# A change to a kernel

A Trainium2 kernel in raw Bass. Each change is traced through the code before it is run; then its result is given, and at the end why.

## The inputs

From the reference program:

~~~python
D_MODEL = 1024
BATCH = 1
SEQ = 512
DEPTH = 2
N_A = DEPTH // 2
N_B = DEPTH - N_A
POOL_WINDOWS = (2, 4, 8, 16)
POOL_GROUP = D_MODEL // len(POOL_WINDOWS)
N_HEADS = 16
HEAD_DIM = 64
N_KV_GROUPS = 4
HEADS_PER_GROUP = N_HEADS // N_KV_GROUPS
CMP_STRIDE = 16
CMP_LEN = 2 * CMP_STRIDE
CMP_HIDDEN = 128
SLC_BLOCK = 64
N_SELECT = 16
WINDOW = 512
Q_BLOCK = 64
N_BRANCH = 3
ROPE_THETA = 500000.0
ROT_DIM = HEAD_DIM // 4
D_FF = 2816
CONV_W = 3
PLE_DIM = 256
EPS = 1e-6
NEG = -1e30
FORCE_SCORE = 1e4
N_Q_HEADS = 8
N_KV_HEADS = 2
GROUP = N_Q_HEADS // N_KV_HEADS
WINDOW_2 = 128
ATTN_BLOCK = WINDOW_2
Q_WIDTH = N_Q_HEADS * HEAD_DIM
KV_WIDTH = N_KV_HEADS * HEAD_DIM
NUM_BUCKETS = 32
MAX_DISTANCE = 128
CONV_CHANNELS = D_MODEL // 2
CONV_WIDTH = 31
EVEN_IN = Q_WIDTH + 2 * KV_WIDTH + 2 * CONV_CHANNELS
EVEN_CAT = Q_WIDTH + CONV_CHANNELS
LRU_WIDTH = D_MODEL
LRU_HEADS = 8
LRU_BLOCK = LRU_WIDTH // LRU_HEADS
LRU_CONV_WIDTH = 4
RG_LRU_C = 8.0
RMS_EPS = 1e-6
LN_EPS = 1e-5
def setup_inputs(seed=0):
    out = dict(first_inputs(seed))
    for name, value in second_inputs(seed + 1).items():
        if name != "x":
            out[name + "_2"] = value
    return out
def setup_inputs(seed=0):
    import zlib
    import numpy as np
    out = dict(_drawn_inputs(seed))
    spreads = {}
    factors = {'norm_kv': 4.431,
     'cmp_pos_k': 8.0,
     'ffn_conv_b': 2.669,
     'norm_ple': 5.079,
     'norm_ffn1_2': 4.685,
     'norm_mix_2': 3.375,
     'norm_ffn2_2': 5.568,
     'attn_sinks_2': 27.675,
     'conv_ln_g_2': 22.066,
     'conv_ln_b_2': 22.727,
     'gate_a_b_2': 47.764,
     'gate_x_b_2': 31.503,
     'norm_final_2': 22.041,
     'conv_b_b_2': 8.0,
     'lru_conv_b_2': 4.387,
     'rel_bias_2': 3.17}
    for name, (base, spread) in spreads.items():
        noise = np.random.default_rng([zlib.crc32(name.encode()), seed]).standard_normal(out[name].shape)
        drawn = base * np.exp(spread * noise) if base else spread * noise
        out[name] = jnp.asarray(drawn.astype(out[name].dtype))
    for name, factor in factors.items():
        out[name] = (out[name] * factor).astype(out[name].dtype)
    return out
~~~

## The kernel

This version passes the check below. Parts that the changes do not touch are left out, as marked.

~~~python
from contextlib import ExitStack
import concourse.bass as bass
import numpy as np
from concourse import mybir
F32 = mybir.dt.float32
F32R = mybir.dt.float32r
BF16 = mybir.dt.bfloat16
I32 = mybir.dt.int32
ALU = mybir.AluOpType
ACT = mybir.ActivationFunctionType
AX = mybir.AxisListType.X
P = 128
# ... lines 13 to 15 left out
ND = D // P
DFF = 2816
NF = DFF // P
# ... lines 19 to 31 left out
TAPS = 31
PAD = 3
CC = 4
# ... lines 35 to 54 left out
STAGES = [("pool", 1, 16, 8)]
# ... lines 56 to 64 left out
J0, TILES, SEGS_BEFORE = {}, [], [0]
for _name, _jobs, _tiles, _segs in STAGES:
    J0[_name] = len(TILES)
# ... lines 68 to 72 left out
SEG0 = {n: SEGS_BEFORE[J0[n]] for n, _, _, _ in STAGES}
# ... lines 74 to 97 left out
NEXT_PREP = {"pool": "up0", "down0": "ple0", "ple0": "kv", "wout0": "up1", "down1": "ple1", "ple1": "final1",
# ... lines 99 to 119 left out
TAPS_EACH, LN_AT = 7, (4, 6)
SCORE_AT = ((0, 0, P), (0, P, 2 * P), (1, 0, 2 * P), (1, 2 * P, 2 * P))
UNITS = 2 * NH
FIRST_TAPS, EIN_TAPS = 8, {1: 5, 2: 8, 3: 8, 4: 8, 5: 7}
TAP_STEPS = [(1, _t) for _t in range(FIRST_TAPS)]
# ... lines 125 to 128 left out
TAP_PLACE = {_s: _i for _i, _s in enumerate(TAP_STEPS)}
# ... lines 130 to 141 left out
def pairs(eng, n, body, peel=0):
    if n > 2:
        for i in range(peel):
            body(i)
        with eng.Fori(peel, n - 1) as i:
            body(i)
        body(n - 1)
    else:
        for i in range(n):
            body(i)
def build(nc, a, stop_after=None):
    with ExitStack() as ctx:
        def sb(name, shape, dt=F32, to=ctx):
            return to.enter_context(nc.sbuf_tensor(name, shape, dt))
        def sem(name):
            return ctx.enter_context(nc.semaphore(name))
# ... lines 158 to 179 left out
        ones = sb("ones", [P, P])
# ... lines 181 to 241 left out
        with ExitStack() as part:
# ... lines 243 to 258 left out
            cy = sb("cy", [P, CC, T], to=part)
# ... lines 260 to 275 left out
        bank = [ctx.enter_context(nc.psum_tensor(f"bank{i}", [P, T], F32)) for i in range(8)]
        STAT, CONV_A, CONV_G, MISC, LN = 4, 5, 6, 7, 7
# ... lines 278 to 284 left out
        seg_done = sem("seg_done")
# ... lines 286 to 323 left out
        glu_sig, glu_done, y_seed, y_tap, y_tap_first, y_made = (
            sem(n) for n in ("glu_sig", "glu_done", "y_seed", "y_tap", "y_tap_first", "y_made"))
        y_part = sem("y_part")
        part_of_tap = [tap_parts[:, i] for i in range(6)]
        v_turned = sem("v_turned")
        bias_hi, ident_kept, taps_made, zeroed = sem("bias_hi"), sem("ident_kept"), sem("taps_made"), sem("zeroed")
        k_kept, v_kept = sem("k_kept"), sem("v_kept")
        ln_mm, ln_vec, ln_sq, ln_act, ln_hi, ln_lo = (
            sem(n) for n in ("ln_mm", "ln_vec", "ln_sq", "ln_act", "ln_hi", "ln_lo"))
        r_seed, r_tap, rc_hi, rc_lo = (sem(n) for n in ("r_seed", "r_tap", "rc_hi", "rc_lo"))
        lam_vec, lam_act, lgate_done, g_sig = (sem(n) for n in ("lam_vec", "lam_act", "lgate_done", "g_sig"))
# ... lines 335 to 340 stand in the diff
        def input_of(n, k):
            return (g_hi[:, k], g_lo[:, k]) if n == 2 and k < EARLY else (h_hi[:, k], h_lo[:, k])
# ... lines 343 to 349 left out
        squares_of = (hid[:, 0], hid[:, 1], sq[:], silu_g[:])
        def col(name, m):
            at = VC[name] + m
            return vec[:, at:at + 1] if isinstance(at, int) else vec[:, bass.ds(at, 1)]
# ... lines 354 to 359 left out
        def _(sp):
# ... lines 361 to 402 left out
            for stage in enabled:
                if stage == "pool":
                    for half in range(2):
                        chunks = slice(half * ND // 2, (half + 1) * ND // 2)
                        sp.dma_start(x[:, chunks], a["x"][:, chunks]).then_inc(x_loaded[half], 16)
# ... lines 408 to 410 left out
                if stage in ("down0", "down1"):
                    l = int(stage[-1])
                    sp.wait_ge(hid_done, NF * (l + 1))
                    sp.dma_start(taps_in[:, :, PAD:], a["p"][l]).then_inc(p_loaded, 16)
                if stage == "ein":
                    sp.wait_ge(seg_done, SEG0["ein"])
# ... lines 417 to 437 left out
        def _(pe):
# ... lines 439 to 444 left out
            def stats(prep):
                n = PREP_OF[prep]
                if n == 0:
                    pe.wait_ge(const_set, 3)
                pe.wait_ge(sq_added, 9 * (n + 1))
                pe.matmul(bank[STAT][:], ones[:], sq_sum[:], start=True, stop=True).then_inc(stat_done, 1)
            def final_stats():
# ... lines 452 to 458 left out
                for t in range(NT):
                    mm = pe.matmul(bank[STAT][:, t:t + 1], sq[:, blocks[t]], ones[:, 0:1], start=False, stop=t == NT - 1,
                                   skip_group_check=True)
                mm.then_inc(stat_done, 1)
                for t in range(NT):
                    pe.wait_ge(fold_set, 3 + t + 1)
                    mm = pe.matmul(bank[CONV_A][:, blocks[t]], ones[:], hid[:, 0, blocks[t]], start=True, stop=True)
                mm.then_inc(stat_done, 1)
            def stats_of_both(stage):
                pe.wait_ge(fold_set, 2)
                pe.wait_ge(sq_added, 9 * (PREP_OF[stage] + 1))
                pe.matmul(bank[STAT][:], ones[:], sq_sum_two, start=True, stop=False)
                pe.matmul(bank[STAT][:], eps_ones[:], sq_sum[:], start=False, stop=True).then_inc(stat_done, 1)
                pe.matmul(bank[CONV_A][:], ones[:], sq_sum[:], start=True, stop=True).then_inc(stat_done, 1)
            def up(n):
                stage = f"up{n}"
                def body(i):
                    for u in range(2):
                        f, slot = 2 * i + u, (J0[stage] + u) % 2
                        pe.wait_ge(w_lo_done, J0[stage] + f + 1)
                        for g in range(2):
                            pe.wait_ge(acc_free, FREE0[stage] + 2 * f + g - 3)
                            for k in range(ND):
                                if u == 0 and g == 0:
# ... lines 483 to 490 stand in the diff
                stage, nxt = f"down{n}", NEXT_PREP[f"down{n}"]
                pe.wait_ge(acc_free, FREE0[stage] - 2)
                def body(i):
                    for u in range(4):
                        m, half, slot = 2 * i + u // 2, u % 2, (J0[stage] + u) % 2
                        pe.wait_ge(w_lo_done, J0[stage] + 4 * i + u + 1)
                        if half == 0:
                            pe.wait_ge(x_ready, x_before(nxt) + m - 1)
                        piece_by_piece = isinstance(i, int) and i == 0 and u == 1
                        if not piece_by_piece:
                            pe.wait_ge(act_lo_done, NF * n + HALF_F * (half + 1) + 1)
                        for k in range(HALF_F):
                            kk = half * HALF_F + k
                            if piece_by_piece:
                                pe.wait_ge(act_lo_done, NF * n + kk + 2)
                            mm = three(bank[u // 2][:], *tile_of(slot, k), act_hi[:, kk], act_lo[:, kk],
                                       kk == 0, kk == NF - 1)
                        mm.then_inc(seg_done, 1)
                pairs(pe, ND // 2, body, peel=1)
            def ple(l):
                stage = f"ple{l}"
                pe.wait_ge(x_ready, x_before(stage) + ND - 1)
                def body(i):
                    for u in range(2):
# ... lines 515 to 521 left out
                        mm.then_inc(seg_done, 1)
# ... lines 523 to 528 left out
                        mm.then_inc(seg_done, 1)
                pairs(pe, ND // 2, body, peel=1)
            def dense(stage, q, hi, lo, ready, base, residual=None, after=None, chunks=ND, banks=(0, 1, 2, 3)):
                j = J0[stage] + q
                pe.wait_ge(w_lo_done, j + 1)
                for g in range(2):
# ... lines 535 to 543 left out
                    mm.then_inc(seg_done, 1)
# ... lines 545 to 555 left out
            def pool():
# ... lines 557 to 571 left out
                def mix(m):
# ... lines 573 to 579 left out
                    mm.then_inc(seg_done, 1)
# ... lines 581 to 596 left out
            def attention_inputs():
# ... lines 598 to 605 left out
                for q in range(2):
                    j = J0["vproj"] + q
                    pe.wait_ge(w_lo_done, j + 1)
                    for kk in range(4):
                        k = 4 * q + kk
                        for t in range(NT):
# ... lines 612 to 617 left out
                            if k == ND - 1 or (k == 3 and t == NT - 1):
                                mm.then_inc(seg_done, 1)
# ... lines 620 to 626 left out
                mm.then_inc(seg_done, 1)
# ... lines 628 to 638 left out
                mm.then_inc(seg_done, 1)
# ... lines 640 to 763 left out
            def even():
# ... lines 765 to 772 left out
                def part_of(out, at):
                    for k in range(ND):
                        mm = three(out, *tile_of(j % 2, at + k), h_hi[:, k], h_lo[:, k], k == 0, k == ND - 1)
                    mm.then_inc(seg_done, 1)
# ... lines 777 to 786 left out
                def turn_values():
# ... lines 788 to 791 left out
                    mm.then_inc(v_turned, 1)
# ... lines 793 to 806 left out
                def turn(u, x):
# ... lines 808 to 813 left out
                    else:
                        pe.wait_ge(y_tap, MOVED_AT[1])
# ... lines 816 to 820 left out
                def pv(u, x):
                    r, half = u // 2, u % 2
                    if half == 0 and x == 0:
                        if r:
                            pe.wait_ge(o_lo_done, ND + r)
                        else:
                            pe.wait_ge(y_tap, MOVED_AT[2])
# ... lines 828 to 833 left out
                def taps(first, last):
                    for tap in range(first, min(last, PE_TAPS)):
                        if tap == 0:
                            pe.wait_ge(taps_made, 1)
                            pe.wait_ge(glu_zero, 1)
                            pe.wait_ge(glu_done, CC)
                        mm = pe.matmul(bank[MISC][:], tap_diag[:, tap], glu[:, CC - 1, tap:tap + T], start=tap == 0,
                                       stop=tap == PE_TAPS - 1)
                        if tap == PE_TAPS - 1:
# ... lines 843 to 856 stand in the diff
                    for n in chunks:
                        pe.wait_ge(w_lo_done, j + 1 + n // 2)
                        pe.wait_ge(exp_done, 5 * (E_UNITS - 1 + n // 2))
                        for k in ks:
                            if k >= CC:
                                pe.wait_ge(ln_lo, k - CC + 1)
                            else:
                                pe.wait_ge(o_lo_done, ND + k + 1)
                            mm = three(bank[n][:], *tile_of((j + n // 2) % 2, n % 2 * ND + k), e_hi[:, k], e_lo[:, k],
                                       k == 0, k == CC - 1)
                        if end:
                            mm.then_inc(seg_done, 1)
# ... lines 869 to 896 left out
            def even_output():
                for q in range(2, 4):
                    dense("wout1", q, e_hi, e_lo, o_lo_done, ND, residual="up3")
            def odd():
# ... lines 901 to 911 left out
                for q in range(2):
                    dense("rec", q, h_hi, h_lo, h_lo_done, H_COUNT["mixo"],
                          after=lambda n: stats("mixo") if n == 0 else None)
# ... lines 915 to 918 left out
                    dense("ogate", q, h_hi, h_lo, h_lo_done, H_COUNT["mixo"],
                          after=lambda n: lru_gates({0: 5, 2: 6, 3: 7}[n]) if n in (0, 2, 3) else None)
# ... lines 921 to 927 stand in the diff
                        for k in ks:
                            if k < 6:
# ... lines 930 to 934 left out
                        if ks[-1] == ND - 1:
                            mm.then_inc(seg_done, 1)
# ... lines 937 to 965 left out
        def _(act):
            def split_w(j, count=None, segs=None):
                if j >= n_jobs:
                    return
                act.wait_ge(w_loaded[j % 2], 16 * (j // 2 + 1) if count is None else count)
                if j >= 2:
                    act.wait_ge(seg_done, SEGS_BEFORE[j - 1] if segs is None else segs)
                n = TILES[j] * P
                act.activation(w_hi[j % 2][:, 0:n], w_raw[j % 2][:, 0:n], ACT.Copy).then_inc(w_hi_done, 1)
# ... lines 975 to 978 left out
            def root(prep):
                n = PREP_OF[prep]
                act.wait_ge(stat_done, n + 1)
                act.activation(rs[:], bank[STAT][:], ACT.Sqrt, bias=eps[:, 0:1], scale=1.0 / D).then_inc(root_done, 1)
# ... lines 983 to 994 left out
            def prepare(prep, m):
                if prep in GAIN:
# ... lines 997 to 1001 left out
                    if isinstance(m, int):
# ... lines 1003 to 1006 left out
            def conv_up(l):
                stage = f"up{l}"
                n0, j0, s0 = l * NF, J0[stage], SEG0[stage]
                split_w(j0 + (1 if l else 2))
                root(stage)
                def body(i):
                    for u in range(2):
                        f, j = 2 * i + u, j0 + u + 2
                        if l == 0 and isinstance(f, int) and f == 0:
                            pass
                        elif not isinstance(i, int):
                            split_w(j, 16 * (j // 2 + 1) + 16 * i, s0 + 2 * f + 2)
                        elif f < NF - 1:
                            split_w(j0 + f + 2)
                        act.wait_ge(hid_done, n0 + f)
                        for g in (1, 0):
                            wait_apart(acc_free, FREE0[stage] + 2 * f + 2)
# ... lines 1024 to 1029 stand in the diff
                        act.activation(act_hi[:, f], hid[:, u], ACT.Copy).then_inc(act_hi_done, 1)
                pairs(act, NF // 2, body, peel=1 - l)
            def glu_up(n):
                stage = f"up{n}"
                n0, j0, s0 = n * NF, J0[stage], SEG0[stage]
                def body(i):
                    for u in range(2):
                        f, j = 2 * i + u, j0 + u
                        if isinstance(i, int):
                            split_w(j0 + f + 1)
                            if f == 0 and n == 2:
                                roots_of_both()
                            elif f == 0:
                                root(stage)
# ... lines 1044 to 1050 left out
                pairs(act, NF // 2, body, peel=1)
            def down(n):
                stage, nxt = f"down{n}", NEXT_PREP[f"down{n}"]
                j0, s0 = J0[stage], SEG0[stage]
                def body(i):
# ... lines 1056 to 1067 stand in the diff
                act.activation(sq[:], x[:, m], ACT.Square).then_inc(sq_done, 1)
                act.wait_ge(sq_added, at + 2)
# ... lines 1070 to 1080 left out
            def ple(l):
                stage, nxt = f"ple{l}", NEXT_PREP[f"ple{l}"]
                j0, s0 = J0[stage], SEG0[stage]
# ... lines 1084 to 1086 left out
                split_w(j0 + 1)
                root(stage)
                split_w(j0 + 2)
                for m in range(ND):
                    u = m % 2
                    if l == 1 and m == ND - 1:
                        act.wait_ge(seg_done, s0 + 2 * m + 1)
# ... lines 1094 to 1098 left out
                    if l == 0:
                        act.wait_ge(x_ready, x_before(nxt) + m + 1)
                        act.activation(h2_hi[:, m], x[:, m], ACT.Copy, scale=col("kv", m)).then_inc(h2_hi_done, 1)
                        act.wait_ge(sq_added, 9 * PREP_OF[nxt] + m + 1)
# ... lines 1103 to 1107 left out
                    act.wait_ge(x_ready, x_before(nxt) + m + 1)
# ... lines 1109 to 1127 left out
            def pool():
# ... lines 1129 to 1131 left out
                def residual_hi(m):
                    act.wait_ge(seg_done, m // 2 * 2 + 2)
# ... lines 1134 to 1151 left out
            def attention_inputs():
# ... lines 1153 to 1168 left out
                for t in range(NT):
                    act.wait_ge(seg_done, SEG0["vproj"] + t + 2)
                    act.activation(vst[:, t, :, :, 0:HD], bank[t][:].rearrange("p (b g d) -> p b g d", b=2, g=NG), ACT.Copy,
                                   scale=rs_col[:, t:t + 1]).then_inc(v_hi_done, 1)
                act.wait_ge(seg_done, SEG0["gates"])
# ... lines 1174 to 1271 left out
                        compressed_hi(3)
# ... lines 1273 to 1282 stand in the diff
                        if tap == 0:
                            act.wait_ge(glu_zero, 1)
                        if tap >= 6:
# ... lines 1286 to 1295 stand in the diff
                        act.wait_ge(glu_done, c + 1)
# ... lines 1297 to 1302 stand in the diff
                for i in range(4):
                    act.wait_ge(flipped, i + 1)
                    act.activation(eb_hi[:, 2 * i:2 * i + 2].rearrange("p h s -> p (h s)"), bank[FLIP_BANKS[i]][:], ACT.Copy,
                                   scale=1.0 / QK_SCALE).then_inc(bias_hi, 1)
                split_w(J0["wout1"])
                act.wait_ge(zeroed, 2)
                act.wait_ge(v_turned, 1)
# ... lines 1310 to 1313 left out
                def exps(u):
                    st = estat[:, u % 2]
                    act.wait_ge(nmax_done, u + 1)
                    if u == 0:
                        act.wait_ge(y_tap_first, TAPS - 1)
# ... lines 1319 to 1331 left out
                def silu_of(c):
                    act.wait_ge(ln_vec, CC + 2 + c)
                    act.activation(cy[:, c], cy[:, c], ACT.Silu, bias=col("ln_b", c), scale=col("ln_g", c)).then_inc(ln_act, 1)
                def cast_of(c):
                    act.wait_ge(ln_act, 2 + c)
                    act.activation(e_hi[:, CC + c], cy[:, c], ACT.Copy).then_inc(ln_hi, 1)
# ... lines 1338 to 1340 left out
                for u in range(E_UNITS):
# ... lines 1342 to 1347 left out
                    if u == LN_AT[0] + 1:
                        for c in range(CC):
                            act.wait_ge(ln_vec, c + 1)
                            act.activation(squares_of[c], cy[:, c], ACT.Square).then_inc(ln_sq, 1)
# ... lines 1352 to 1354 left out
                act.activation(rs[:], bank[LN][:], ACT.Sqrt, bias=eps[:, 1:2], scale=1.0 / (CC * P)).then_inc(ln_act, 1)
# ... lines 1356 to 1364 left out
            def lam_exp():
                act.wait_ge(lam_vec, 1)
                act.activation(lt[:, 1], lt[:, 0], ACT.Exp, scale=-1.0).then_inc(lam_act, 1)
            def odd():
# ... lines 1369 to 1448 left out
                split_w(J0["wout2"])
# ... lines 1450 to 1454 left out
                split_w(J0["wout2"] + 1)
# ... lines 1456 to 1460 left out
            for stage in enabled:
# ... lines 1462 to 1464 left out
                elif stage in ("up0", "up1"):
                    conv_up(int(stage[2:]))
# ... lines 1467 to 1474 stand in the diff
                elif stage == "kproj":
                    attention_inputs()
# ... lines 1477 to 1480 left out
                elif stage in ("wout0", "wout1", "wout2"):
                    residual(stage)
                elif stage == "ein":
# ... lines 1484 to 1487 left out
        def _(dve):
            def split_w(j, count=None):
                if j >= n_jobs:
                    return
                dve.wait_ge(w_hi_done, j + 1 if count is None else count)
                n = TILES[j] * P
                dve.tensor_tensor(w_lo[j % 2][:, 0:n], w_raw[j % 2][:, 0:n], w_hi[j % 2][:, 0:n].bitcast(F32),
                                  ALU.subtract).then_inc(w_lo_done, 1)
            def norm_factors(prep):
                n = PREP_OF[prep]
                dve.wait_ge(root_done, n + 1)
                dve.reciprocal(rs[:], rs[:]).then_inc(rs_done, 1)
                dve.wait_ge(rs_done, n + 1)
            def split_x(prep, m):
                dve.wait_ge(h_hi_done, H_COUNT[prep] + m + 1)
                dve.scalar_tensor_tensor(out=h_lo[:, m], in0=x[:, m], scalar=col(GAIN[prep], m),
                                         in1=h_hi[:, m].bitcast(F32), op0=ALU.mult, op1=ALU.subtract).then_inc(h_lo_done, 1)
            def add_to_x(prep, m, acc, factor):
                dve.scalar_tensor_tensor(out=x[:, m], in0=acc, scalar=factor, in1=x[:, m], op0=ALU.mult,
                                         op1=ALU.add).then_inc(x_ready, 1)
                dve.wait_ge(x_ready, x_before(prep) + m + 1)
            def start():
                dve.memset(ones[:], 1.0).then_inc(const_set, 1)
# ... lines 1511 to 1527 left out
            def pool():
# ... lines 1529 to 1533 left out
                def residual(m):
                    dve.wait_ge(x_loaded[m // (ND // 2)], 16)
                    dve.wait_ge(seg_done, m + 1)
# ... lines 1537 to 1561 left out
            def conv_up(l):
                stage = f"up{l}"
                n0, j0, s0 = l * NF, J0[stage], SEG0[stage]
# ... lines 1565 to 1568 left out
                def body(i):
                    for u in range(2):
                        f = 2 * i + u
                        for g in range(2):
                            dve.wait_ge(seg_done, s0 + 2 * f + g + 1)
# ... lines 1574 to 1576 left out
                        for n, (tap, g) in enumerate(((1, 1), (1, 0), (0, 1), (0, 0))):
# ... lines 1578 to 1582 left out
                            dve.scalar_tensor_tensor(out=acc, in0=taps_in[:, g, PAD - back:PAD - back + T],
                                                     scalar=col(f"conv{l}_{tap}", g * NF + f), in1=acc,
                                                     op0=ALU.mult, op1=ALU.add).then_inc(tapped, 1)
# ... lines 1586 to 1591 left out
            def glu_up(n):
                stage = f"up{n}"
                n0, j0, s0 = n * NF, J0[stage], SEG0[stage]
                def body(i):
                    for u in range(2):
# ... lines 1597 to 1603 left out
                        dve.wait_ge(seg_done, s0 + 2 * f + 1)
                        dve.tensor_tensor(taps_in[:, u, PAD:], bank[2 * u][:], rs[:], ALU.mult).then_inc(acc_free, 1)
                        dve.wait_ge(seg_done, s0 + 2 * f + 2)
# ... lines 1607 to 1614 left out
            def down(n):
                stage, nxt = f"down{n}", NEXT_PREP[f"down{n}"]
                j0, s0 = J0[stage], SEG0[stage]
                factor = 1.0 if n < 2 else 0.5
                def body(i):
                    for u in range(4):
                        q = 4 * i + u
                        split_w(j0 + u + 1 if not isinstance(i, int) else j0 + q + 1, j0 + q + 2)
                        if u % 2 == 1:
                            m = 2 * i + u // 2
                            dve.wait_ge(seg_done, s0 + q + 1)
# ... lines 1626 to 1650 left out
            def ple(l):
                stage, nxt = f"ple{l}", NEXT_PREP[f"ple{l}"]
                j0, s0 = J0[stage], SEG0[stage]
# ... lines 1654 to 1666 left out
                for m in range(ND):
                    u = m % 2
                    dve.wait_ge(seg_done, s0 + 2 * m + 1)
                    dve.tensor_tensor(ple_t[:, u], bank[2 * u][:], rs[:], ALU.mult).then_inc(acc_free, 1)
                    dve.wait_ge(seg_done, s0 + 2 * m + 2)
# ... lines 1672 to 1689 left out
            def angles(part):
# ... lines 1691 to 1698 left out
                if part == 3:
                    dve.wait_ge(trig_step, 3)
                    dve.tensor_scalar(ang[0][:], ang[1][:], 1.0 / TWO_PI, MAGIC, ALU.mult, ALU.add).then_inc(trig_step, 1)
                    dve.wait_ge(trig_step, 4)
                    dve.tensor_scalar(ang[0][:], ang[0][:], -MAGIC, None, ALU.add).then_inc(trig_step, 1)
                for i, c in enumerate((C1, C2, C3)):
                    if part == 4 + i // 2:
                        dve.wait_ge(trig_step, 5 + i)
                        dve.scalar_tensor_tensor(out=ang[2 if i == 2 else 1][:], in0=ang[0][:], scalar=-c, in1=ang[1][:],
                                                 op0=ALU.mult, op1=ALU.add).then_inc(trig_step, 1)
# ... lines 1709 to 1713 left out
                if part == 7:
                    dve.wait_ge(trig_step, 10)
                    dve.scalar_tensor_tensor(out=ang[3][:], in0=ang[2][:], scalar=np.pi / 2, in1=ang[0][:], op0=ALU.add,
                                             op1=ALU.add).then_inc(trig_step, 1)
# ... lines 1718 to 1727 left out
            def rope_end(r, out):
# ... lines 1729 to 1746 left out
                else:
                    dve.tensor_tensor(out, t, c, ALU.add).then_inc(roped, 1)
# ... lines 1749 to 1762 left out
            def attention_inputs():
# ... lines 1764 to 1771 left out
                for q in range(4):
                    for n in (2 * q, 2 * q + 1):
                        dve.wait_ge(seg_done, SEG0["kproj"] + n + 1)
# ... lines 1775 to 1796 left out
                for t in range(NT):
                    dve.wait_ge(seg_done, SEG0["vproj"] + t + 2)
# ... lines 1799 to 1803 left out
                dve.wait_ge(seg_done, SEG0["gates"] + 1)
# ... lines 1805 to 1809 left out
                dve.wait_ge(seg_done, SEG0["gates"] + 2)
# ... lines 1811 to 1820 left out
                for n in range(2 * 4):
                    if n % 2 == 0 and n:
                        split_w(J0["qproj"] + n // 2 + 1)
                    dve.wait_ge(seg_done, SEG0["qproj"] + n + 1)
# ... lines 1825 to 1917 left out
            def keep_lo(u, x):
                n = 3 * u + x
                at, span, spare = n % SLOTS * T, use_span(x), 1 - J0["wout0"] % 2
# ... lines 1921 to 1923 left out
            def add_halves(s):
# ... lines 1925 to 1928 left out
                dve.tensor_tensor(o_f[c % 2][half * HD:(half + 1) * HD], bank[6 + s % 2][0:HD], e4[0:HD, s % 2], ALU.add)\
                    .then_inc(o_sum, 1)
# ... lines 1931 to 1942 stand in the diff
                dve.reciprocal(rs[:, NT:2 * NT], rs[:, 0:NT]).then_inc(rs_done, 1)
                dve.wait_ge(rs_done, n + 1)
                dve.wait_ge(act_lo_done, 6 * NF)
# ... lines 1946 to 1952 left out
            def even():
                tapped_now = 0
                def conv_taps(count):
                    nonlocal tapped_now
                    count = min(count, len(TAP_STEPS) - tapped_now)
                    for i in range(tapped_now, tapped_now + count):
                        c, tap = TAP_STEPS[i]
                        if (c, tap - 1) in TAP_PLACE:
                            dve.wait_ge(y_tap, TAP_PLACE[c, tap - 1] + 1)
                        else:
                            dve.wait_ge(glu_zero, 1)
                            dve.wait_ge(glu_done, c + 1)
                            dve.wait_ge(y_seed, c + 1)
                        if tap == TAPS - 1:
                            dve.wait_ge(y_made, 1)
                            dve.tensor_tensor(cy[:, c], cy[:, c], bank[MISC][:], ALU.add).then_inc(y_tap, 1)
                            continue
                        held = c in ACC_BANKS and i < MOVED_AT[c]
                        acc = bank[ACC_BANKS[c]][:] if held else cy[:, c]
                        out = acc if held and i < MOVED_AT[c] - 1 else cy[:, c]
                        dve.scalar_tensor_tensor(out=out, in0=glu[:, c, tap:tap + T], scalar=col("cb_w", tap * CC + c),
# ... lines 1974 to 1983 stand in the diff
                        to = eq[:, n - 8] if n >= 8 else hid[:, c % 2] if n % 2 == 0 else taps_in[:, c % 2, PAD:]
                        dve.tensor_tensor(to, bank[n % 4][:], rs[:], ALU.mult).then_inc(acc_free, 1)
                    if q < 4:
                        dve.wait_ge(glu_sig, q + 1)
                        dve.tensor_tensor(glu[:, q, TAPS - 1:], hid[:, q % 2], taps_in[:, q % 2, PAD:], ALU.mult)\
                            .then_inc(glu_done, 1)
                    if q == 4:
                        dve.wait_ge(e_loaded, 16 * 5)
                        dve.wait_ge(diag_mm, 1)
# ... lines 1993 to 1999 stand in the diff
                    rows = slice(half * HD, (half + 1) * HD)
# ... lines 2001 to 2009 left out
                conv_taps(6)
                dve.wait_ge(seg_done, SEG0["einv"] + 2)
                dve.tensor_tensor(hid[:, 0], bank[4][:], rs[:], ALU.mult).then_inc(acc_free, 1)
                split_w(J0["wout1"])
# ... lines 2014 to 2022 left out
                def factor(u):
# ... lines 2024 to 2027 left out
                    dve.tensor_tensor(st[:, 2], st[:, 2], st[:, 0], ALU.add).then_inc(fac_done, 1)
# ... lines 2029 to 2034 left out
                for u in range(E_UNITS):
# ... lines 2036 to 2040 left out
                    if u == LN_AT[0] + 1:
                        dve.wait_ge(ln_mm, 1)
                        for c in range(CC):
                            dve.scalar_tensor_tensor(out=cy[:, c], in0=bank[LN][:], scalar=-1.0 / (CC * P), in1=cy[:, c],
                                                     op0=ALU.mult, op1=ALU.add).then_inc(ln_vec, 1)
# ... lines 2046 to 2052 left out
                dve.wait_ge(ln_vec, CC + 1)
                for c in range(CC):
                    dve.tensor_tensor(cy[:, c], cy[:, c], rs[:], ALU.mult).then_inc(ln_vec, 1)
                for c in range(CC):
                    dve.wait_ge(ln_hi, c + 1)
                    dve.tensor_tensor(e_lo[:, CC + c], cy[:, c], e_hi[:, CC + c].bitcast(F32), ALU.subtract).then_inc(ln_lo, 1)
                keep_o(3)
            def lam_factors():
                lam = vec[:, VC["lam"]:VC["lam"] + ND]
                count = 0
                def step(ins):
                    nonlocal count
                    ins.then_inc(lam_vec, 1)
                    count += 1
                    dve.wait_ge(lam_vec, count)
                step(dve.scalar_tensor_tensor(out=lt[:, 0], in0=lam, scalar=-1.0, in1=lam, op0=ALU.mult, op1=ALU.max))
                dve.wait_ge(lam_act, 1)
                step(dve.tensor_scalar(lt[:, 2], lt[:, 1], 2.0, None, ALU.add))
                step(dve.reciprocal(lt[:, 2], lt[:, 2]))
                step(dve.tensor_tensor(lt[:, 3], lt[:, 1], lt[:, 2], ALU.mult))
                step(dve.tensor_tensor(lt[:, 4], lt[:, 3], lt[:, 3], ALU.mult))
                step(dve.tensor_scalar(lt[:, 5], lt[:, 4], 1.0 / 17, None, ALU.mult))
                for d in (15, 13, 11, 9, 7, 5, 3):
                    step(dve.scalar_tensor_tensor(out=lt[:, 5], in0=lt[:, 5], scalar=1.0 / d, in1=lt[:, 4], op0=ALU.add,
                                                  op1=ALU.mult))
                step(dve.scalar_tensor_tensor(out=lt[:, 5], in0=lt[:, 5], scalar=1.0, in1=lt[:, 3], op0=ALU.add, op1=ALU.mult))
                step(dve.tensor_scalar(lt[:, 2], lam, -1.0, 0.0, ALU.mult, ALU.max))
                step(dve.scalar_tensor_tensor(out=lt[:, 0], in0=lt[:, 5], scalar=2.0, in1=lt[:, 2], op0=ALU.mult, op1=ALU.add))
                step(dve.tensor_scalar(sp4[:], lt[:, 0], 4.0, None, ALU.mult))
                step(dve.tensor_scalar(sp8[:], lt[:, 0], -8.0, None, ALU.mult))
                assert count == LAM_STEPS
            def odd():
# ... lines 2085 to 2089 left out
                def evict(c):
                    dve.wait_ge(seg_done, SEG0["rec"] + c + 1)
# ... lines 2092 to 2094 left out
                def conv(c):
                    src = taps_in[:, c % 2]
                    dve.wait_ge(r_seed, c + 1)
                    for i, tap in enumerate((2, 1, 0)):
                        if i:
                            dve.wait_ge(r_tap, 3 * c + i)
                        dve.scalar_tensor_tensor(out=rc[:, c], in0=src[:, tap:tap + T], scalar=col("lru_w", tap * ND + c),
                                                 in1=rc[:, c], op0=ALU.mult, op1=ALU.add).then_inc(r_tap, 1)
                def scan(c):
# ... lines 2104 to 2107 left out
                    dve.tensor_tensor_scan(rc[:, c], expv[:, c % 4], ri[:, c], 0.0, ALU.mult, ALU.add).then_inc(l_scan, 1)
                def gate_in(c):
                    dve.wait_ge(seg_done, SEG0["ogate"] + c + 1)
# ... lines 2111 to 2165 left out
                split_w(J0["wout2"])
# ... lines 2167 to 2170 left out
                split_w(J0["wout2"] + 1)
# ... lines 2172 to 2177 left out
            for stage in enabled:
# ... lines 2179 to 2181 left out
                elif stage in ("up0", "up1"):
                    conv_up(int(stage[2:]))
# ... lines 2184 to 2191 stand in the diff
                elif stage == "kproj":
                    attention_inputs()
# ... lines 2194 to 2197 left out
                elif stage in ("wout0", "wout1", "wout2"):
                    residual(stage)
                elif stage == "ein":
# ... lines 2201 to 2204 left out
        def _(pool):
# ... lines 2206 to 2210 left out
            def add(prep, m):
# ... lines 2212 to 2219 left out
                pool.tensor_tensor(sq_sum[:], sq_sum[:], square, ALU.add).then_inc(sq_added, 1)
# ... lines 2221 to 2224 left out
            def squares_of_both():
# ... lines 2226 to 2228 left out
                for m in range(ND):
# ... lines 2230 to 2233 left out
                    pool.tensor_tensor(sq_sum[:], sq_sum[:], sq[:], ALU.add).then_inc(sq_added, 1)
                    pool.wait_ge(sq_done, done + 2 * m + 2)
                    pool.wait_ge(sq_added, added + 2 * m + 2)
                    pool.tensor_tensor(sq_sum_two, sq_sum_two, silu_g[:], ALU.add).then_inc(sq_added, 1)
            def split_hidden(n):
                def body(i):
                    for u in range(2):
                        f = 2 * i + u
                        pool.wait_ge(act_hi_done, NF * n + f + 1)
# ... lines 2243 to 2305 left out
            def even():
                pool.wait_ge(h_lo_done, H_COUNT["mixe"] + 1)
                pool.memset(kz[:], 0.0).then_inc(zeroed, 1)
                pool.memset(vz[:], 0.0).then_inc(zeroed, 1)
                at = VC["cb_w"] + CC - 1
                taps = vec[:, at:at + CC * (PE_TAPS - 1) + 1:CC].unsqueeze(2).broadcast_to([P, PE_TAPS, P])
# ... lines 2312 to 2316 left out
                for tap in range(TAPS - 1):
                    pool.wait_ge(y_part, tap + 1)
                    if tap:
                        pool.wait_ge(y_tap_first, tap)
                    pool.tensor_tensor(cy[:, 0], cy[:, 0], part_of_tap[tap % 6], ALU.add).then_inc(y_tap_first, 1)
                for u in range(E_UNITS):
                    pool.wait_ge(fac_done, 2 * u + 2)
# ... lines 2324 to 2329 stand in the diff
                    pool.wait_ge(rc_hi, c + 1)
                    pool.tensor_tensor(r_lo[:, c], rc[:, c], r_hi[:, c].bitcast(F32), ALU.subtract).then_inc(rc_lo, 1)
# ... lines 2332 to 2522 left out
~~~

## The check

Each version is built for the chip and then run in the instruction-level simulator with its race detector on. The run must end, and the outputs must be finite and agree with the reference within bounds. A version can fail by a data race, a semaphore race, a deadlock, NaN or inf, wrong values, a read of memory that it has not written, or a refusal by the build. The simulator fills memory that was never written with NaN and refuses most reads of bytes that still belong to an earlier tile.

## Change 1, to the kernel above

~~~diff
--- before.py
+++ after.py
@@ -335,6 +335,7 @@
         l_exp, l_tanh, l_sqrt, l_in, l_mul, l_ri, l_scan = (
             sem(n) for n in ("l_exp", "l_tanh", "l_sqrt", "l_in", "l_mul", "l_ri", "l_scan"))
         y_lo_v = sem("y_lo_v")
+        ln_add = sem("ln_add")
         gel_done, y_done, y_hi, y_lo, e_norm, glu_zero = (sem(n) for n in ("gel_done", "y_done", "y_hi", "y_lo", "e_norm", "glu_zero"))
         out_ready, stored = sem("out_ready"), sem("stored")
         fold_set, sq_sum_two = sem("fold_set"), hid[:, 1]
@@ -483,8 +484,10 @@
                                     pe.wait_ge(h_lo_done, H_COUNT[stage] + k + 1)
                                 mm = three(bank[2 * u + g][:], *tile_of(slot, g * ND + k), *input_of(n, k),
                                            k == 0, k == ND - 1)
+                                if n == 0 and isinstance(i, int) and (i, u, g, k) == (0, 1, 1, 4):
+                                    stats(stage)
                             mm.then_inc(seg_done, 1)
-                            if isinstance(i, int) and i == 0 and 2 * f + g == {0: 2, 2: 1}.get(n, 0):
+                            if n and isinstance(i, int) and i == 0 and 2 * f + g == {2: 1}.get(n, 0):
                                 (stats_of_both if n == 2 else stats)(stage)
                 pairs(pe, NF // 2, body, peel=1)
             def down(n):
@@ -843,14 +846,14 @@
                             mm.then_inc(y_made, 1)
                 def layer_sums(i):
                     if i == 0:
-                        pe.wait_ge(y_tap_first, TAPS - 1)
+                        pe.wait_ge(ln_add, 2)
+                        pe.matmul(bank[LN][:], ones[:], squares_of[0], start=True, stop=False)
                         pe.wait_ge(y_tap, len(TAP_STEPS))
+                        mm = pe.matmul(bank[LN][:], ones[:], cy[:, CC - 1], start=False, stop=True)
                     else:
                         pe.wait_ge(ln_vec, CC)
-                    for c in range(CC):
-                        if i:
-                            pe.wait_ge(ln_sq, c + 1)
-                        mm = pe.matmul(bank[LN][:], ones[:], (cy[:, c], squares_of[c])[i], start=c == 0, stop=c == CC - 1)
+                        pe.wait_ge(ln_add, 2 + CC - 1)
+                        mm = pe.matmul(bank[LN][:], ones[:], squares_of[0], start=True, stop=True)
                     mm.then_inc(ln_mm, 1)
                 def output(chunks, ks, end=False):
                     j = J0["wout1"]
@@ -921,7 +924,8 @@
             def odd_output():
                 stage = "wout2"
                 j = J0[stage]
-                for chunks, ks in (((0, 1), (0, 1, 2, 3)), ((0, 1), (4, 5)), ((2, 3), range(6)), ((0, 1), (6, 7)), ((2, 3), (6, 7))):
+                for chunks, ks in (((0, 1), (0, 1, 2, 3)), ((0, 1), (4, 5)), ((2, 3), (0, 1, 2, 3)), ((0, 1), (6, 7)),
+                                    ((2, 3), (4, 5, 6, 7))):
                     for n in chunks:
                         pe.wait_ge(w_lo_done, j + 1 + n // 2)
                         pe.wait_ge(acc_free, FREE0["ogate"] + ND - 2 + n // 2 * 2)
@@ -1024,6 +1028,8 @@
                             act.activation(bank[CONV_A + g][:], taps_in[:, g, PAD:], ACT.Identity,
                                            bias=col(f"conv{l}_b", g * NF + f), scale=col(f"conv{l}_2", g * NF + f))\
                                 .then_inc(seeded, 1)
+                        if isinstance(i, int) and f == NF - 1:
+                            split_w(j0 + f + 2)
                         act.wait_ge(tapped, 4 * (n0 + f) + 3)
                         act.activation(silu_g[:], bank[CONV_G][:], ACT.Silu).then_inc(silu_done, 1)
                         wait_apart(hid_done, n0 + f + 1)
@@ -1056,12 +1062,13 @@
                     for u in range(4):
                         q, j = 4 * i + u, j0 + u
                         if isinstance(i, int):
-                            split_w(j0 + q + 1)
+                            if q or n >= 2:
+                                split_w(j0 + q + 1)
                         else:
                             split_w(j + 1, 16 * ((j + 1) // 2 + 1) + 32 * i, s0 + q)
                         if u % 2 == 1:
                             prepare(nxt, 2 * i + u // 2)
-                pairs(act, ND // 2, body)
+                pairs(act, ND // 2, body, peel=1 if n < 2 else 0)
             def squares_of_both(m):
                 at = 9 * PREP_OF["final1"] + 2 * m
                 act.wait_ge(sq_added, at + 1)
@@ -1273,10 +1280,14 @@
             def residual(stage):
                 nxt = NEXT_PREP[stage]
                 for q in range(4):
-                    if (stage, q) not in (("wout1", 0), ("wout2", 0)):
+                    if stage == "wout0" or q >= 2:
                         split_w(J0[stage] + q + 1)
+                    elif q == 0:
+                        split_w(J0[stage] + 2)
                     for g in range(2):
                         prepare(nxt, 2 * q + g)
+                    if (stage, q) == ("wout1", 1):
+                        lam_exp()
             def even():
                 def first_products(start, end):
                     for tap in range(start, end):
@@ -1286,10 +1297,11 @@
                             act.wait_ge(y_tap_first, tap - 5)
                         act.activation(part_of_tap[tap % 6], glu[:, 0, tap:tap + T], ACT.Copy, scale=col("cb_w", tap * CC))\
                             .then_inc(y_part, 1)
+                split_w(J0["ein"] + 1)
+                root("mixe")
                 for c in range(6):
-                    split_w(J0["ein"] + c + 1)
-                    if c == 0:
-                        root("mixe")
+                    if c == 5:
+                        split_w(J0["ein"] + 6)
                     if c < 4:
                         act.wait_ge(acc_free, FREE0["ein"] + 2 * c + 2)
                         act.activation(taps_in[:, c % 2, PAD:], taps_in[:, c % 2, PAD:], ACT.Sigmoid).then_inc(glu_sig, 1)
@@ -1297,6 +1309,7 @@
                         to = bank[ACC_BANKS[c]][:] if c in ACC_BANKS else cy[:, c]
                         act.activation(to, glu[:, c, TAPS - 1:], ACT.Identity, bias=col("cb_b", c),
                                        scale=col("cb_w", (TAPS - 1) * CC + c)).then_inc(y_seed, 1)
+                        split_w(J0["ein"] + c + 2)
                     if c >= 1:
                         first_products(6 * (c - 1), 6 * c)
                 act.activation(ident_r[:], ident[:], ACT.Copy).then_inc(ident_kept, 1)
@@ -1467,8 +1480,6 @@
                 elif stage.startswith("up"):
                     glu_up(int(stage[2:]))
                 elif stage.startswith("down"):
-                    if stage == "down4":
-                        lam_exp()
                     down(int(stage[4:]))
                 elif stage.startswith("ple"):
                     ple(int(stage[3:]))
@@ -1931,12 +1942,22 @@
             def residual(stage):
                 nxt = NEXT_PREP[stage]
                 for q in range(4):
-                    if (stage, q) not in (("wout1", 0), ("wout2", 0)):
+                    if stage == "wout0" or q >= 2:
                         split_w(J0[stage] + q + 1)
+                    elif q == 0:
+                        for m in range(2):
+                            dve.wait_ge(seg_done, SEG0[stage] + m + 1)
+                            add_to_x(nxt, m, bank[m][:], 1.0)
+                        split_w(J0[stage] + 2)
+                        split_x(nxt, 0)
+                        split_x(nxt, 1)
+                        continue
                     for m in (2 * q, 2 * q + 1):
                         dve.wait_ge(seg_done, SEG0[stage] + m + 1)
                         add_to_x(nxt, m, bank[m % 4][:], 1.0)
                         split_x(nxt, m)
+                    if (stage, q) == ("wout1", 1):
+                        lam_factors()
             def final():
                 n = PREP_OF["final2"]
                 dve.wait_ge(root_done, n + 1)
@@ -1974,10 +1995,11 @@
                                                  in1=acc, op0=ALU.mult, op1=ALU.add).then_inc(y_tap, 1)
                     tapped_now += count
                 dve.memset(glu[:, :, 0:TAPS - 1], 0.0).then_inc(glu_zero, 1)
+                split_w(J0["ein"] + 1)
+                norm_factors("mixe")
                 for q in range(6):
-                    split_w(J0["ein"] + q + 1)
-                    if q == 0:
-                        norm_factors("mixe")
+                    if q == 5:
+                        split_w(J0["ein"] + 6)
                     for n in (2 * q, 2 * q + 1):
                         dve.wait_ge(seg_done, SEG0["ein"] + n + 1)
                         c = n // 2
@@ -1993,7 +2015,11 @@
                         dve.tensor_tensor(diag[:], bank[MISC][0:8, 0:BLOCK_F + 1], outside[:], ALU.add).then_inc(diag_vec, 1)
                         dve.tensor_scalar(nsinks[:], sinks[:], -1.0, None, ALU.mult).then_inc(diag_vec, 1)
                     if q in EIN_TAPS:
-                        conv_taps(EIN_TAPS[q])
+                        conv_taps(min(5, EIN_TAPS[q]))
+                    if q < 4:
+                        split_w(J0["ein"] + q + 2)
+                    if q in EIN_TAPS:
+                        conv_taps(EIN_TAPS[q] - min(5, EIN_TAPS[q]))
                 dve.wait_ge(zeroed, 1)
                 dve.wait_ge(seg_done, SEG0["einv"] + 1)
                 for half in range(2):
@@ -2184,8 +2210,6 @@
                 elif stage.startswith("up"):
                     glu_up(int(stage[2:]))
                 elif stage.startswith("down"):
-                    if stage == "down4":
-                        lam_factors()
                     down(int(stage[4:]))
                 elif stage.startswith("ple"):
                     ple(int(stage[3:]))
@@ -2324,6 +2348,19 @@
                     for t in range(NT):
                         e = eprobs[u % 3][:, t, P if t == 0 else 0:]
                         pool.tensor_scalar(e, e, estat[:, u % 2, 3, t:t + 1], 1.0, ALU.mult, ALU.mult).then_inc(e_norm, 1)
+                    if u == 2:
+                        pool.wait_ge(y_tap_first, TAPS - 1)
+                        pool.wait_ge(v_turned, 1)
+                        pool.wait_ge(y_tap, TAP_PLACE[1, TAPS - 2] + 1)
+                        pool.tensor_tensor(squares_of[0], cy[:, 0], cy[:, 1], ALU.add).then_inc(ln_add, 1)
+                        pool.wait_ge(y_tap, TAP_PLACE[2, TAPS - 2] + 1)
+                        pool.wait_ge(ln_add, 1)
+                        pool.tensor_tensor(squares_of[0], squares_of[0], cy[:, 2], ALU.add).then_inc(ln_add, 1)
+                    if u == LN_AT[0] + 1:
+                        for c in range(1, CC):
+                            pool.wait_ge(ln_sq, c + 1)
+                            pool.wait_ge(ln_add, 1 + c)
+                            pool.tensor_tensor(squares_of[0], squares_of[0], squares_of[c], ALU.add).then_inc(ln_add, 1)
                 pool.wait_ge(ln_mm, 2)
             def odd():
                 def lo_of_rec(c):
~~~

### Trace

1. The diff, in order.
 - New semaphore `ln_add`.
 - PE `up`: for n = 0 the `stats` call (bank 4) moves inside the k loop at (0,1,1,4).
 - PE `layer_sums`: the four-matmul sums become two matmuls (i = 0) or one (i = 1) into bank[LN], reading `squares_of[0]` = hid[:, 0].
 - PE `odd_output`: chunks 2 and 3 take k 0-3, then 4-7.
 - ACT `conv_up`: extra `split_w(j0 + NF + 1)` at f = 21. ACT `down`: the q = 0 split is dropped and one trip is peeled for n < 2.
 - ACT and DVE `residual`: job J0+2 is split at q = 0 for wout1 and wout2; DVE does both adds first; the lam work moves here from down4.
 - ACT and DVE `even`: the splits of jobs 2-5 move later in their trips; taps are cut into 5 plus the rest.
 - Pool `even`: running sums into hid[:, 0] at u = 2 and u = 5, incrementing `ln_add`.

2. `up0` stats. With f = 1, g = 1 the acc_free wait is FREE0 + 2 + 1 - 3 = FREE0, so no eviction of this stage is needed before `stats`. The next trip, f = 2, g = 0, waits FREE0 + 1, which DVE can give once `rs` exists. Bank 4 is not the open accumulation bank (2*1+1 = 3), so start=True there clears other bits only. For n = 1 and n = 3 up, `.get(n, 0)` still gives 0, and for n = 2 it gives 1. This placement is sound.

3. Job count of up into down. NF = 22, so f = 20 splits j0+22 (down's first job) and f = 21 now splits j0+23, down's second. That split waits for SEGS_BEFORE[j0+22], all segments of up. At this point ACT has already waited acc_free FREE0 + 2*21 + 2, so f = 21 is evicted. PE can finish up without this split. In `down`, q = 0 skips it when n < 2; q = 1 splits down's j0+2 with SEGS_BEFORE = s0+1. The symbolic trip i = 1, u = 0 waits s0+4. Each job is split once, and the DVE order is unchanged. Closed.

4. `residual`. For wout1 and wout2 the old sequence was q = 1, 2, 3 → J0+2, J0+3, J0+4. The new one is q = 0, 2, 3 → the same jobs. ACT waits SEGS_BEFORE[J0+1] before overwriting w_hi; DVE has waited for both segments of q = 0, and `w_hi_done` after that. ACT then runs `prepare(nxt, 0)`, for which x_ready already comes from the two adds placed before the DVE split. No cycle.

5. Lam work. Could ACT and DVE block one another at q = 1? DVE does `split_x(nxt, 3)`, which needs ACT's prepare 3; ACT then waits `lam_vec` 1, DVE's first step; DVE waits `lam_act` 1. It progresses. Whether `lt`, `sp4` or `sp8` share bytes with tensors live at wout1 depends on allocations left out.

6. `even` splits. ACT: J+1, then J+2..J+5 in c = 0..3, then J+6 at c = 5. DVE: the same order. At c = 0 ACT splits J+2 after `glu_done` 1, and DVE reaches its half after making glu[0]. At c = 1 DVE runs five taps needing `y_seed` 2, which ACT signals before its split of J+3. At q = 2 the tap split is 5 + 3 and `y_seed` 3 again precedes the ACT split. At q = 4 no split falls due, and 5 + 3 = 8 taps. No cycle appears.

7. `odd_output`. Chunks (0,1) take 0-3, 4-5, 6-7; (2,3) take 0-3 and 4-7. Every k is covered once, and `ks[-1] == ND - 1` is met for all four chunks, in order 0, 1, 2, 3. The per-k waits are left out, except that the `k < 6` branch is by k and not by group.

8. Pool sums, counts. u = 2: ln_add goes 0→1→2, with a wait ≥ 1 between. u = 5: c = 1, 2, 3 wait 2, 3, 4 and leave 5; PE waits 2 + 4 - 1 = 5. Only Pool increments it. All operands are SBUF, legal for Pool. Does hid[:, 0] still hold values for the turn? `pool.wait_ge(v_turned, 1)` covers that read. ACT later writes Square into hid[:, 0] after `ln_vec` 1, which follows `ln_mm` 1, after both PE reads. DVE's change of cy[:, 0..2] also follows `ln_mm` 1, and so the Pool reads. This part is ordered.

9. Could Pool stall at u = 2 for ever on `TAP_PLACE[2, TAPS - 2] + 1`? The unit body of DVE is left out, so a cycle is not shown by printed lines.

10. PE `layer_sums(0)`, the bank. `STAT, CONV_A, CONV_G, MISC, LN = 4, 5, 6, 7, 7`: LN and MISC are both bank 7. Bank 7 holds the PE-computed taps of channel 3: `pe.matmul(bank[MISC][:], tap_diag[:, tap], ...)`. DVE reads them at the step (3, 30): `dve.tensor_tensor(cy[:, c], cy[:, c], bank[MISC][:], ALU.add).then_inc(y_tap, 1)`.
 Before the change both waits, including `pe.wait_ge(y_tap, len(TAP_STEPS))`, stood before the first matmul into bank[LN]. Now the matmul on `squares_of[0]` with start=True comes before that wait. Its only guard is `ln_add` ≥ 2.

11. What does `ln_add` 2 imply? Pool waited for y_tap to cover step (2, 29), the last of channel 2. It implies nothing about (3, 30), unless that step stands earlier in TAP_STEPS. The full list is left out, but PE still waits for the whole count just before it reads cy[:, 3], so channel 3 is treated as the one that ends last. Then DVE's read of bank 7 and PE's overwrite have no order through these semaphores. If PE wins, cy[:, 3] receives channel sums.

12. Could another wait order them? PE's earlier waits in unit 4 could imply DVE progress. The ein trips took 36 steps plus `conv_taps(6)`; the rest plausibly falls in the unit loops. The PE loop is left out, so that no other wait orders the two is likely but not proven. The Trainium skill's PSUM page says a TensorE write and a VectorE read of one bank and quadrant at once is a collision, and a missing order there is reported by the race detector too.

13. Weighing. Splits, residual and the counts of `ln_add` close. The unseen points are the aliasing of `lt` and a Pool stall. The leading finding is the write into bank 7 ahead of the y_tap wait. Forecast: a data race on bank 7 between the DVE add of the PE taps and the first layer-sum matmul.

Verdict before the run: it fails with a data race (chance of passing: 36 in 100).

### Result

The version failed with a data race.

~~~text
PsumBankConflict: PSUM bank conflict (core 0): DVE READ(bank7) and the earlier PE WRITE(bank7) both use PSUM bank 7, partitions 0-31, and nothing orders them: the earlier instruction is PE instruction #7561 and engine DVE is only synchronized with PE instructions through #7526.
Prior Instruction I-6520 :  PE Matmult wait:S[ln_add]>=2 out=[dt.float32@bank7_set:[[512, 128], [1, 512]]] in=[dt.float32@hid_set:[[1024, 128], [1, 512]], dt.float32@ones_set:[[128, 128], [1, 128]]] start_tensor_calc=True stop_tensor_calc=False tile_size=(128, 128) tile_position=(0, 0) 
Current Instruction I-15420 : DVE TensorTensor wait:S[y_made]>=1 out=[dt.float32@cy_set+1536:[[2048, 128], [1, 512]]] in=[dt.float32@cy_set+1536:[[2048, 128], [1, 512]], dt.float32@bank7_set:[[512, 128], [1, 512]]] op=AluOpType.add  update:S[y_tap]++1
~~~

## Trying a fix

Steps 10 and 11 found this fault. PE I-6520, which waits only for `ln_add` >= 2, writes bank7 with nothing ordering it after DVE I-15420, the `y_tap` add that reads `bank[MISC]`. The `y_tap` wait must precede the first layer-sum matmul.

~~~diff
--- before.py
+++ after.py
@@ -848,6 +848,6 @@
                     if i == 0:
                         pe.wait_ge(ln_add, 2)
+                        pe.wait_ge(y_tap, len(TAP_STEPS))
                         pe.matmul(bank[LN][:], ones[:], squares_of[0], start=True, stop=False)
-                        pe.wait_ge(y_tap, len(TAP_STEPS))
                         mm = pe.matmul(bank[LN][:], ones[:], cy[:, CC - 1], start=False, stop=True)
                     else:
~~~

The full `y_tap` count includes DVE's add from bank 7, so both layer-sum matmuls then follow that read. Change 1 already waited for the same count right after the first layer-sum matmul, and that matmul increments nothing, so no new cycle arises. The two-matmul sum is kept. PE I-6520 had already passed `ln_add` >= 2, so Pool does not stall at u = 2. The remaining risk is a second fault that was hidden, most likely the bytes of `lt`, `sp4` or `sp8` at wout1. Chance of passing: 82 in 100.

The patched version passed the check.

The run confirms that the order is closed and that nothing else the check looks for was hidden behind it; the patched version was not run on a chip. The patch cures the fault. It keeps the Pool sums and both matmuls, and gives up the first matmul's head start on the remaining DVE taps. The splits, the moved lam work and the other hunks passed only together, so none is proven alone.

## Why change 1 failed

The rule is in the Trainium skill's PSUM page: two engines that use one bank and quadrant must be ordered, whatever names the code gives the bank. Before the change one `y_tap` wait preceded all four layer-sum matmuls, so it guarded the bank as well as `cy`. On a chip, an overlap raises `PSUM_COLLISION`, and an overwrite that lands first puts channel sums into `cy[:, 3]`. Harm is possible there; not run.

The trace in hindsight. The forecast was right. Steps 10 and 11 decided it, and both hold. The message's words "nothing orders them" also answer step 12: no other PE wait ordered the two.

Step 1 says that in `even` the splits of jobs 2-5 move later in their trips, which is wrong. They move from the start of a trip to inside the trip before it: `split_w(J0["ein"] + c + 2)` in trip c replaces the split at the head of trip c + 1. None comes later in its engine's order, and some come earlier, such as ACT's split of J+3, now ahead of `first_products` in trip 1. Step 6 places them correctly.

Step 11 guessed the order of `TAP_STEPS`, and step 12 the unit loops, both from left-out lines. The pass of the patched version settles, for the checker, the stall doubt of step 9 and the `lt` doubt of step 5.

To carry over. When a matmul is moved ahead of a wait, look up every other name of its PSUM bank and check that the remaining waits cover the last read or write by another engine under each name. A wait kept for an SBUF operand may also have been the bank's only guard.
